# A change to a kernel

A Trainium2 kernel in raw Bass. Each change is traced through the code before it is run; then its result is given, and at the end why.

## The inputs

From the reference program:

~~~python
D_MODEL = 1024
BATCH = 1
SEQ = 512
DEPTH = 2
DEC_BATCH = 8
DEC_SEQ = 16
PAST_LEN = 128
CHUNK = 64
N_A = DEPTH // 2
N_B = DEPTH - N_A
GLA_HEADS = 4
GLA_DK = D_MODEL // 2 // GLA_HEADS
GLA_DV = D_MODEL // GLA_HEADS
GLA_RANK = 16
GLA_TAU = 16.0
GLA_BLOCK = 16
QK_W = GLA_HEADS * GLA_DK
V_W = GLA_HEADS * GLA_DV
GLA_IN = 2 * QK_W + 2 * V_W + GLA_RANK
ATT_HEADS = 16
ATT_KV_HEADS = 2
ATT_GROUP = ATT_HEADS // ATT_KV_HEADS
HEAD_DIM = D_MODEL // ATT_HEADS
KV_W = ATT_KV_HEADS * HEAD_DIM
WINDOW = 128
D_FF = 2816
CONV_W = 3
EPS = 1e-6
kernel_name = 'yoco_gla_swa_sink_convffn_stream_step'
_drawn_inputs = setup_inputs
def setup_inputs(seed: int = 0) -> dict:
    key = jax.random.key(seed)
    ks = jax.random.split(key, 32)
    f32 = jnp.float32
    def nrm(k, shape, scale=1.0):
        return jax.random.normal(k, shape, f32) * scale
    win_rows = min(WINDOW, PAST_LEN)
    return {
        'x_prompt': nrm(ks[0], (BATCH, SEQ, D_MODEL)),
        'x_sample': nrm(ks[1], (DEC_BATCH, DEC_SEQ, D_MODEL)),
        'state_gla': nrm(ks[2], (N_A, DEC_BATCH, GLA_HEADS, GLA_DK, GLA_DV)),
        'cache_k': nrm(ks[3], (DEC_BATCH, win_rows, ATT_KV_HEADS, HEAD_DIM)),
        'cache_v': nrm(ks[4], (DEC_BATCH, win_rows, ATT_KV_HEADS, HEAD_DIM)),
        'state_ffn_conv': nrm(ks[5], (DEPTH, DEC_BATCH, CONV_W - 1, 2 * D_FF)),
        'norm_mix': 1.0 + nrm(ks[6], (DEPTH, D_MODEL), 0.05),
        'norm_ffn': 1.0 + nrm(ks[7], (DEPTH, D_MODEL), 0.05),
        'norm_kv': 1.0 + nrm(ks[8], (D_MODEL,), 0.05),
        'norm_final': 1.0 + nrm(ks[9], (D_MODEL,), 0.05),
        'gla_w_in': nrm(ks[10], (N_A, D_MODEL, GLA_IN), D_MODEL ** -0.5),
        'gla_w_g2': nrm(ks[11], (N_A, GLA_RANK, QK_W), GLA_RANK ** -0.5),
        'gla_b_g2': nrm(ks[12], (N_A, QK_W), 0.1),
        'gla_g_onorm': 1.0 + nrm(ks[13], (N_A, GLA_DV), 0.05),
        'gla_w_out': nrm(ks[14], (N_A, V_W, D_MODEL), V_W ** -0.5),
        'w_kv': nrm(ks[15], (D_MODEL, 2 * KV_W), D_MODEL ** -0.5),
        'att_w_q': nrm(ks[16], (N_B, D_MODEL, ATT_HEADS * HEAD_DIM), D_MODEL ** -0.5),
        'att_sinks': nrm(ks[17], (N_B, ATT_HEADS), 1.0),
        'att_w_o': nrm(ks[18], (N_B, ATT_HEADS * HEAD_DIM, D_MODEL), (ATT_HEADS * HEAD_DIM) ** -0.5),
        'ffn_w_up': nrm(ks[19], (DEPTH, D_MODEL, 2 * D_FF), D_MODEL ** -0.5),
        'ffn_conv_w': nrm(ks[20], (DEPTH, CONV_W, 2 * D_FF), CONV_W ** -0.5),
        'ffn_conv_b': nrm(ks[21], (DEPTH, 2 * D_FF), 0.02),
        'ffn_w_down': nrm(ks[22], (DEPTH, D_FF, D_MODEL), D_FF ** -0.5),
    }
def setup_inputs(seed=0):
    import zlib
    import numpy as np
    out = dict(_drawn_inputs(seed))
    spreads = {}
    factors = {'att_sinks': 8.0, 'ffn_conv_b': 2.986}
    for name, (base, spread) in spreads.items():
        noise = np.random.default_rng([zlib.crc32(name.encode()), seed]).standard_normal(out[name].shape)
        drawn = base * np.exp(spread * noise) if base else spread * noise
        out[name] = __import__('jax').numpy.asarray(drawn.astype(out[name].dtype))
    for name, factor in factors.items():
        out[name] = (out[name] * factor).astype(out[name].dtype)
    return out
~~~

## The kernel

This version passes the check below. Parts that the changes do not touch are left out, as marked.

~~~python
from contextlib import ExitStack
import concourse.bass as bass
from concourse import mybir
ALU = mybir.AluOpType
ACT = mybir.ActivationFunctionType
AX = mybir.AxisListType
F32 = mybir.dt.float32
F32R = mybir.dt.float32r
BF16 = mybir.dt.bfloat16
D = 1024
SEQ = 512
NS, SL = 8, 16
T = SEQ + NS * SL
KT = D // 128
TT = T // 128
HALF = T // 2
# ... lines 17 to 21 left out
NIT = FT // 2
CW = SEQ + 2 + NS * (SL + 2)
CC = CW - 2
NH, HD, KVH, WIN, CH = 16, 64, 2, 128, 64
EPS = 1e-6
def build(nc, A, O):
    ctx = ExitStack()
    with ctx:
        top = [16512]
        def at(name, shape, dt, offset):
            return nc.alloc_sbuf_tensor_at(name, shape, dt, offset=offset)
# ... lines 33 to 45 left out
        def sem(name):
            return ctx.enter_context(nc.semaphore(name))
        x_area, xs_area = area(4 * KT * T), area(8 * KT * T)
        X = at("x_res", [128, KT, T], F32, x_area)
# ... lines 50 to 57 left out
        DH = at("d_hi", [128, 2, D], F32R, d_area)
        DL = at("d_lo", [128, 2, D], F32R, d_area + 8 * D)
        e_area = area(12 * KT * T)
        ident = sb("ident", [128, 128])
        ones = sb("ones", [128, 128])
        RB = sb("rstd_cols", [128, T])
        RT = sb("rstd_rows", [128, TT])
        ss_area = area(4 * T)
        SS = at("sum_sq", [128, T], F32, ss_area)
        NVEC = 54
        NW = sb("vectors", [128, NVEC])
        CWT = sb("conv_taps", [128, 4, 2 * FT])
# ... lines 70 to 77 left out
        SSH = sb("head_sq", [128, 20])
        RH = sb("head_rstd", [128, 20])
        EO = sb("even_odd", [128, 2])
# ... lines 81 to 85 left out
        NM = sb("neg_max", [128, 2, 4])
        SE = sb("sink_exp", [128, 2, 4])
        ES = sb("exp_sum", [128, 2, 4])
# ... lines 89 to 95 left out
        SQ = at("squares", [128, 2, T], F32, e_area + 12 * KT * T - 8 * T)
# ... lines 97 to 129 left out
        YHF = [at(f"gated_hi_last{j}", [128, T], F32R, fo[0] - size([128, 4, CC], F32) + 4 * CC * j) for j in range(2)]
        YLF = [at(f"gated_lo_last{j}", [128, T], F32R, fo[0] - size([128, 4, CC], F32) + 4 * CC * (2 + j)) for j in range(2)]
# ... lines 132 to 134 left out
        TLC = fb("tail_cols", [128, NIT, 4, 18])
        TLR = fb("tail_rows", [72, NIT, 128])
# ... lines 137 to 139 left out
        KCR = at("cache_k_rows", [128, NS, KVH, 2, HD], F32, e_area)
        P = at("probs", [128, 2, 4 * 3 * CH], F32, e_area)
        KTD = at("keys_cols", [128, KVH, SEQ], F32, e_area + 8192)
        VP = at("v_prompt", [128, TT - 1, KVH, HD], F32, e_area + 12288)
        QS = at("seq_queries", [128, NS, KVH, 4 * SL], F32, e_area + 14336)
        PTA = at("probs_cols_window", [128, 2, 512], F32, e_area + 18432)
        PTB = at("probs_cols_own", [128, 2, 512], F32, e_area + 22528)
        KCT = at("seq_keys_cols", [128, KVH, NS, WIN + SL], F32, e_area + 26624)
        QF = at("q_cols", [128, KT // 2, T // CH, 2, CH], F32, e_area + 35840)
        KD = at("keys_twice", [128, TT, KVH, 2, HD], F32, d_area)
        V4 = at("v_new_rows", [128, KVH, HD], F32, d_area + 5120)
# ... lines 151 to 158 stand in the diff
        s_const = sem("s_const")
        s_xin = [[sem(f"s_xin{t}_half{f}") for t in range(TT)] for f in range(2)]
        xsq_done = sem("xsq_done")
        s_raw = [sem("s_raw0"), sem("s_raw1")]
        s_draw = sem("s_draw")
        s_setup = sem("s_setup")
        full = sem("full")
        free = sem("free")
# ... lines 167 to 170 left out
        dlo = sem("dlo")
# ... lines 172 to 174 left out
        ss_done = sem("ss_done")
        rt_sq = sem("rt_sq")
        rstd = sem("rstd")
# ... lines 178 to 215 left out
        silu = sem("silu")
        y_done = sem("y_done")
        yh = sem("yh")
        yl = sem("yl")
        st_c = sem("st_c")
# ... lines 221 to 227 stand in the diff
        r_free = sem("r_free")
        v_free = sem("v_free")
        gated_r = sem("gated_r")
        s_out = sem("s_out")
        s_sink = sem("s_sink")
# ... lines 233 to 239 stand in the diff
        qz = sem("qz")
        a_sc = sem("a_sc")
        a_chain = sem("a_chain")
        a_sum = sem("a_sum")
        a_nm = sem("a_nm")
# ... lines 245 to 255 left out
        w_in = A["gla_w_in"][0]
# ... lines 257 to 259 left out
        pieces += [(A["gla_w_out"][0], 256 * n) for n in range(4)]
        later = {T_KV // 2: (A["w_kv"], 0)}
        later.update({T_AQ // 2 + n: (A["att_w_q"][0], 256 * n) for n in range(4)})
        later.update({T_AO // 2 + n: (A["att_w_o"][0], 256 * n) for n in range(4)})
        U_C, U_X, U_RS, U_GL, U_KQ, U_Z = 0, 1, 9, 10, 12, 20
        X_SLOTS, RS_SLOT, GL_SLOT = (2, 3, 0), 2, 1
        U_OT, U_WO = 24, 29
        FFN_UNITS = 6 + 12 * (NIT - 1) + 2 + KT
        U_KV = U_WO + KT + FFN_UNITS
        U_Q, U_KT, U_KC = U_KV + 4, U_KV + 8, U_KV + 10
        U_AO = U_KC + 6
        U_F = [U_WO + KT, U_AO + KT]
        U_Y = U_F[1] + FFN_UNITS
        XF = [KT, 4 * KT]
# ... lines 274 to 280 stand in the diff
        SC_B, TR_B, O_B, ST_B, VR_B = 2, 3, 5, (4, 6, 7), (0, 1)
        def group_end(n):
            if n < 0:
                return 2 * TT
            return min(2 * TT + (26 * (n + 1) + 7) // 15, GROUPS) if n < STEPS - TT else min(22 + n, GROUPS)
# ... lines 286 to 289 left out
        V_MIX, V_FFN, V_KV, V_FIN, V_ON, V_BG = 0, 16, 32, 40, 48, 50
        def unit(u, n=HALF):
# ... lines 292 to 296 left out
        def round_tile(act, n0, i=0, inc=1):
# ... lines 298 to 300 left out
            act.activation(WH[:, n0 % 4, :, :], WRAW[:, p0 % 2, :, half:half + 128],
                           ACT.Copy).then_inc(hi_done, inc)
# ... lines 303 to 308 left out
        def fm_tile(pe, n0, u0, i=0, wstep=4, ustep=4, fresh=None, release=False):
# ... lines 310 to 330 left out
        def tm_unit(pe, n0, u0, groups, i=0, fresh=None, release=False):
# ... lines 332 to 344 left out
        def stat_cols(pe, u, norm):
            pe.wait_ge(ss_done, (KT + 1) * norm)
# ... lines 347 to 352 left out
        def load_table(act, f):
            if tables[0]:
                act.wait_ge(s_table, tables[0])
            act.activation(TBL[:, :], eps[:, 0:1], f).then_inc(s_table, 1)
            tables[0] += 1
        def root_cols(act, u):
            act.wait_ge(full, u + 1)
            act.activation(halves(RB[:, :]), unit(u), ACT.Sqrt, bias=eps[:, 0:1], scale=1.0 / D).then_inc(rt_sq, 1)
# ... lines 361 to 363 left out
        SSF = sb("final_sums", [128, TT])
        TBL = sb("table_out", [128, 1])
        eps = EPSC = sb("eps", [128, 2])
        EV = sb("bands", [128, 4])
        assert top[0] <= 229344, top[0]
        def invert(v, count):
            v.wait_ge(rt_sq, count + 1)
            v.reciprocal(RB[:, :], RB[:, :]).then_inc(rstd, 1)
        def round_x(act, k, vec):
            act.activation(XH[:, k, :], X[:, k, :], ACT.Copy, scale=NW[:, vec + k:vec + k + 1]).then_inc(xh_done, 1)
        def rest_x(v, k, vec, base):
            v.wait_ge(xh_done, base + k + 1)
            v.scalar_tensor_tensor(out=XL[:, k, :], in0=X[:, k, :], scalar=NW[:, vec + k:vec + k + 1],
                                   in1=f32(XH[:, k, :]), op0=ALU.mult, op1=ALU.subtract).then_inc(xl_done, 1)
        def square_x(act, k, norm, k2=None, i=0):
            n = (KT + 1) * (norm - 1) + k
            if n:
                act.wait_ge(ss_done, n + 4 * i)
            x = X[:, k, :] if k2 is None else X[:, bass.ds(k2, 1), :].rearrange("p a t -> p (a t)")
            act.activation(SQ[:, k % 2, :], x, ACT.Square).then_inc(sq_done, 1)
# ... lines 384 to 405 left out
        def clear_sums(pool, norm):
            pool.wait_ge(full, STATS_READ[norm])
            pool.memset(SS[:, :], 0.0).then_inc(ss_done, 1)
        def add_squares(pool, k, norm, i=0):
            n = (KT + 1) * (norm - 1) + k
            pool.wait_ge(sq_done, KT * (norm - 1) + k + 1 + 4 * i)
            pool.wait_ge(ss_done, n + 1 + 4 * i)
            pool.tensor_tensor(SS[:, :], SS[:, :], SQ[:, k % 2, :], ALU.add).then_inc(ss_done, 1)
        def add_x(v, m, u0, i=0, ustep=12, inc=1):
            v.wait_ge(full, u0 + 1 + ustep * i)
            v.tensor_tensor(halves(X[:, m, :]), halves(X[:, m, :]), unit(u0), ALU.add).then_inc(free, inc)
        def fu(i0):
            return 0 if i0 == 0 else 6 + 12 * (i0 - 1)
        def fpos(first, last=False):
            if last:
                return [0, 1], list(range(4, 12)), [2, 3]
            return ([1, 3], None, [4, 5]) if first else ([0, 1], list(range(2, 10)), [10, 11])
        TAILS = (range(6), range(6, NIT))
        def ffn_pe(pe, L):
            t0, u0 = T_F[L], U_F[L]
            def up(js, us, base, i0, i, first):
                for j, u in zip(js, us):
                    fm_tile(pe, t0 + 4 * i0 + j, u0 + base + u, i, 4, 12, fresh=XLF[L] if first and j == 0 else None)
                    if first and j == 0:
                        stat_cols(pe, u0 + 2, NORM_F[L])
            def down(base, us, i0, i):
                for m, u in enumerate(us):
                    w = u0 + base + u
                    if m == 0:
                        pe.wait_ge(yl, 2 * (NIT * L + i0) + 2 + 2 * i)
                    pe.wait_ge(dlo, 4 * (NIT * L + i0) + m // 2 + 1 + 4 * i)
                    pe.wait_ge(free, w - 3 + 12 * i)
                    for k in range(2):
                        for a, (wt, y) in enumerate(((DH, YH), (DH, YL), (DL, YH))):
                            for f in range(2):
                                mm = pe.matmul(PS[:, 2 * (w % 4) + f, 0:HALF], wt[:, k, 128 * m:128 * m + 128],
# ... lines 442 to 464 stand in the diff
                b = fu(i0)
                up([0, 1], gu, b, i0, i, first)
                if final:
                    up([2, 3], vu, b, i0, i, first)
                if du:
                    down(b, du, i0 - 1, i)
                if not final:
                    up([2, 3], vu, b, i0, i, first)
            pe.wait_ge(s_str, 96 * (L + 1))
            pe.wait_ge(free, u0 - 3)
            for n in range(NIT):
                b = 2 * (u0 % 4) + n // 8
                pe.transpose(PS[:, b, 64 * (n % 8):64 * (n % 8) + 64], STR[:, n, :], ident[0:64, 0:64])
            for c in range(4):
                o = 64 * (NIT - 8) + 2 * FT * c
                mm = pe.transpose(PS[:, b, o:o + 2 * FT], CRAW[:, c, :], ident[0:2 * FT, 0:2 * FT])
            mm.then_inc(full, 1)
            step(0, 0, True)
# ... lines 483 to 497 stand in the diff
                w = u0 + u
                if first and j == 0:
                    invert(v, RC[NORM_F[L]])
                    v.wait_ge(rstd, RC[NORM_F[L]] + 1)
                    inc = 2
# ... lines 503 to 505 left out
                if j == 0 and not first:
                    v.wait_ge(tl_g, 2 * (NIT * L + i0) + 2 * i)
# ... lines 508 to 511 left out
                nb = SEQ - HALF
                v.tensor_tensor(UB[:, j, 2:2 + HALF], PS[:, b, 0:HALF], RB[:, 0:HALF], ALU.mult)
                v.tensor_tensor(UB[:, j, 2 + HALF:2 + SEQ], PS[:, b + 1, 0:nb], RB[:, HALF:SEQ], ALU.mult)
                v.tensor_tensor(UB[:, j, SEQ + 2:CW].rearrange("p (s c) -> p s c", s=NS)[:, :, 2:2 + SL],
                                PS[:, b + 1, nb:HALF].rearrange("p (s c) -> p s c", s=NS),
                                RB[:, SEQ:T].rearrange("p (s c) -> p s c", s=NS), ALU.mult).then_inc(free, inc)
            def tile_col(j, i0, i):
                return (FT if j >= 2 else 0) + j % 2 + 2 * i0 + 2 * i
            def conv_taps(j, i0, i):
# ... lines 521 to 523 left out
                v.scalar_tensor_tensor(out=CB[:, j, :], in0=UB[:, j, 1:1 + CC], scalar=CWT[:, 1, bass.ds(c, 1)],
                                       in1=CB[:, j, :], op0=ALU.mult, op1=ALU.add).then_inc(conv, 1)
                v.wait_ge(conv, 2 * n + 1 + 8 * i)
                v.scalar_tensor_tensor(out=CB[:, j, :], in0=UB[:, j, 2:2 + CC], scalar=CWT[:, 2, bass.ds(c, 1)],
                                       in1=CB[:, j, :], op0=ALU.mult, op1=ALU.add).then_inc(conv, 1)
            def gate(j, i0, i):
# ... lines 530 to 535 left out
                v.tensor_tensor(Y[:, j, SEQ:T].rearrange("p (s c) -> p s c", s=NS), a, b, ALU.mult).then_inc(y_done, 1)
            def rest_y(j, i0, i):
# ... lines 538 to 540 left out
                v.tensor_tensor(lo[:, :] if i0 == NIT - 1 else lo, Y[:, j, :], f32(hi[:, :] if i0 == NIT - 1 else hi),
                                ALU.subtract).then_inc(yl, 1)
            def rest_down(c, i0, i):
                v.wait_ge(dhi, 4 * (NIT * L + i0) + c + 1 + 4 * i)
                v.tensor_tensor(DL[:, :, 256 * c:256 * c + 256], DRAW[:, :, 256 * c:256 * c + 256],
                                f32(DH[:, :, 256 * c:256 * c + 256]), ALU.subtract).then_inc(dlo, 1)
# ... lines 547 to 565 left out
            def add_down(i0, i, du):
                for m, u in enumerate(du):
                    add_x(v, m, u0 + fu(i0) + u, i)
# ... lines 569 to 572 left out
            def step(i0, i):
                _, du, vu = fpos(False)
                gate_tiles(i0, i, False, True)
                add_down(i0, i, du)
                value_tiles(i0, i, vu, True, True)
            def first_step():
                gate_tiles(0, 0, True, True)
                for c in range(4):
                    rest_down(c, 0, 0)
                value_tiles(0, 0, fpos(True)[2], True, True)
            def last_step():
                _, du, vu = fpos(False, True)
# ... lines 585 to 590 stand in the diff
            v.tensor_copy(STC[:, 0:8, :].rearrange("p n c -> p (n c)"), PS[:, b, :])
            v.tensor_copy(STC[:, 8:NIT, :].rearrange("p n c -> p (n c)"), PS[:, b + 1, 0:64 * (NIT - 8)]).then_inc(st_c, 1)
            v.tensor_copy(CWT[:, :, :].rearrange("p c t -> p (c t)"),
                          PS[:, b + 1, 64 * (NIT - 8):64 * (NIT - 8) + 8 * FT]).then_inc(free, 1)
            v.wait_ge(st_c, L + 1)
            first_step()
            with v.Fori(0, NIT - 2) as i:
# ... lines 598 to 603 stand in the diff
                add_x(v, m, u0 + b + m)
                if 0 < m < 7 and nextvec is not None:
# ... lines 606 to 617 stand in the diff
                c = (FT if j >= 2 else 0) + j % 2 + 2 * i0 + 2 * i
                act.wait_ge(free, w + 1 + 12 * i)
                act.activation(CB[:, j, :], UB[:, j, 0:CC], ACT.Identity, scale=CWT[:, 0, bass.ds(c, 1)],
                               bias=CWT[:, 3, bass.ds(c, 1)]).then_inc(t0_done, 1)
            def do_silu(j, i0, i):
                act.wait_ge(conv, 8 * (NIT * L + i0) + 2 * j + 2 + 8 * i)
                act.activation(CB[:, j, :], CB[:, j, :], ACT.Silu).then_inc(silu, 1)
            def round_y(j, i0, i):
                act.wait_ge(y_done, 2 * (NIT * L + i0) + j + 1 + 2 * i)
                hi = YHF[j][:, :] if i0 == NIT - 1 else YH[:, j, :]
                act.activation(hi, Y[:, j, :], ACT.Copy).then_inc(yh, 1)
            def round_down(c, i0, i):
                act.activation(DH[:, :, 256 * c:256 * c + 256], DRAW[:, :, 256 * c:256 * c + 256],
                               ACT.Copy).then_inc(dhi, 1)
            def step(i0, i, first=False, ahead=True):
                final = i0 == NIT - 1
                gu, du, vu = fpos(first, final)
                b = fu(i0)
# ... lines 636 to 659 left out
                for c in range(4):
                    if c == 0:
                        act.wait_ge(s_draw, 16 * (n + 1) + 16 * i)
                    if du:
                        act.wait_ge(full, u0 + b + du[2 * c + 1] + 1 + 12 * i)
# ... lines 665 to 668 left out
            step(0, 0, True)
            with act.Fori(0, NIT - 2) as i:
                step(1, i)
            step(NIT - 1, 0, ahead=not last)
            b = fu(NIT - 1) + 12
# ... lines 674 to 680 stand in the diff
            def gather(jj, w, i0, i):
                pool.wait_ge(free, w + 1 + 12 * i)
                a = slice(2 * jj, 2 * jj + 2)
                to = TLC[:, bass.ds(i0 + i, 1), a, :].rearrange("p o a c -> p (o a) c")
                pool.tensor_tensor(to[:, :, 0:2], UB[:, a, SEQ:SEQ + 2],
                                   ones[:, 0:4].rearrange("p (a r) -> p a r", a=2), ALU.mult)
                pool.tensor_tensor(to[:, :, 2:18].rearrange("p a (s r) -> p a s r", s=NS),
                                   UB[:, a, SEQ + 2:CW].rearrange("p a (s c) -> p a s c", s=NS)[:, :, :, SL:SL + 2],
# ... lines 689 to 695 stand in the diff
            step(0, 0, True)
            with pool.Fori(0, NIT - 2) as i:
                step(1, i)
            step(NIT - 1, 0)
        def conv_loads(sp, L):
            for j in range(4):
                src = A["state_ffn_conv"][L].rearrange("s r (h n two c) -> (s r) h n two c", h=2, two=2, c=128)
                sp.dma_start(STR[16 * j:16 * j + 16, :, :], src[:, j // 2, :, j % 2, :]).then_inc(s_str, 16)
# ... lines 704 to 717 stand in the diff
                for q in range(2):
                    p0 = t0 // 2 + 2 * i0 + q
                    sp.wait_ge(lo_done, 2 * p0 - 2 + 4 * i)
                    src = A["ffn_w_up"][L].rearrange("(k p) n -> p k n", p=128)
                    sp.dma_start(WRAW[:, p0 % 2, :, :], src[:, :, bass.ds(q * DFF + 256 * i0 + 256 * i, 256)])\
                        .then_inc(s_raw[p0 % 2], 16)
                n = NIT * L + i0
                if n:
                    sp.wait_ge(dlo, 4 * n + 4 * i)
                sp.dma_start(DRAW[:, :, :], A["ffn_w_down"][L].rearrange("(t p) n -> p t n", p=128)
# ... lines 728 to 736 left out
        def att_sp(sp):
# ... lines 738 to 742 left out
            sp.wait_ge(s_tout, 128)
            for dup in range(2):
                for g in range(KVH):
                    sp.dma_start(KCR[:, :, g, dup, :], A["cache_k"][:, :, g, :].rearrange("s k d -> k s d")).then_inc(s_cache, 16)
            later_piece(sp, T_AQ // 2 + 2)
            sp.wait_ge(free, U_Q)
# ... lines 749 to 751 left out
            sp.dma_start(VC[:, :, :, :].rearrange("p s g d -> p s (g d)"),
                         A["cache_v"].rearrange("s k g d -> k s (g d)")).then_inc(s_vn, 16)
# ... lines 754 to 759 left out
            for s in range(NS):
                r = slice(SL * s, SL * s + SL)
                sp.dma_start(O["k_s"][s, WIN - SL:WIN], KD[r, TT - 1, :, 0, :]).then_inc(s_out, 16)
                sp.dma_start(O["v_s"][s, WIN - SL:WIN], V4[r, :, :]).then_inc(s_out, 16)
            sp.dma_start(O["k_p"][0], KD[:, TT - 2, :, 0, :]).then_inc(s_out, 16)
            sp.dma_start(O["v_p"][0], VP[:, TT - 2, :, :]).then_inc(s_out, 16)
# ... lines 766 to 780 left out
        def att_pe(pe):
            for j in range(2):
                tm_unit(pe, T_KV, U_KV + j, TMU[j], fresh=2 * KT if j == 0 else None)
            pe.wait_ge(ss_done, (KT + 1) * 2)
# ... lines 785 to 788 left out
            mm.then_inc(s_stat, 1)
# ... lines 790 to 792 left out
            mm.then_inc(s_stat, 1)
# ... lines 794 to 905 left out
            for n in range(1, NATT + 3):
                if n < NATT:
                    scores(n)
                if n == NATT + 1:
                    pe.wait_ge(lo_done, T_AO + 1)
                    pe.wait_ge(a_ex, NATT - 1)
                    pe.wait_ge(a_ol, 2 * HALF // CH)
# ... lines 913 to 959 left out
        def att_dve(v):
            v.wait_ge(rt_sq, RC[2] + 1)
            v.reciprocal(RT[:, :], RT[:, :]).then_inc(rstd, 1)
            v.wait_ge(rstd, RC[2] + 1)
            for j, groups in enumerate(TMU):
                u = U_KV + j
                v.wait_ge(full, u + 1)
                if j == 1:
                    v.wait_ge(rt_sq, RC[2] + 2)
# ... lines 969 to 981 left out
            v.wait_ge(s_tout, 128)
# ... lines 983 to 987 left out
            v.tensor_tensor(SKT[:, :], SKB[:, :], HB[:, :], ALU.mult).then_inc(sink_v, 1)
# ... lines 989 to 991 left out
            def maxima(n):
# ... lines 993 to 1004 left out
                v.tensor_reduce(m, sc, AX.X, ALU.max, negate=True).then_inc(a_chain, 1)
# ... lines 1006 to 1009 left out
            def normalise(n):
# ... lines 1011 to 1018 left out
                v.tensor_tensor(p, p, ES[:, b, :].rearrange("p (j k) -> p j k", k=1).to_broadcast([128, 4, w]), ALU.mult)                    .then_inc(a_p, 1)
# ... lines 1020 to 1031 left out
            v.reciprocal(RB[:, :], RB[:, :]).then_inc(rstd, 1)
            v.wait_ge(rstd, RC[2] + 2)
            for j in range(KT):
# ... lines 1035 to 1050 left out
                v.scalar_tensor_tensor(out=QF[:, j // 2, :, j % 2, :].rearrange("p (a c) q -> p a c q", a=2),
                                       in0=unit(u_q(j)).rearrange("p a (c q) -> p a c q", q=CH),
                                       scalar=HD ** -0.5, in1=RB[:, :].rearrange("p (a c q) -> p a c q", a=2, q=CH),
                                       op0=ALU.mult, op1=ALU.mult).then_inc(free, 1)
# ... lines 1055 to 1069 left out
        def att_act(act):
            load_table(act, ACT.Sqrt)
            act.wait_ge(s_stat, 1)
            act.activation(RT[:, :], PS[:, STAT_ROWS, 0:TT], ACT.Sqrt, bias=eps[:, 0:1], scale=1.0 / D).then_inc(rt_sq, 1)
            act.wait_ge(s_stat, 2)
            for f in range(2):
                mm = act.activation(RB[:, f * HALF:(f + 1) * HALF], PS[:, STAT_COLS + f, 0:HALF], ACT.Sqrt,
                                    bias=eps[:, 0:1], scale=1.0 / D)
            mm.then_inc(rt_sq, 1)
# ... lines 1079 to 1090 left out
            def exponentials(n):
# ... lines 1092 to 1096 left out
                for j in range(4):
                    c, y = (j % 2, j // 2) if n < NPR else (j // 2, j % 2)
                    act.activation(probs(n, w * j, w), PS[:, score_bank(n) + c, w * y:w * y + w], ACT.Exp,
                                   bias=NM[:, b, j:j + 1], accum_out=ES[:, b, j:j + 1])
                act.activation(SE[:, b, :], SE[:, b, :], ACT.Exp).then_inc(a_ex, 1)
            def to_sbuf(n):
# ... lines 1103 to 1106 left out
                if key_parts(n)[0]:
                    act.activation(PTA[:, b, :], PS[:, prob_bank(0), :], ACT.Copy).then_inc(a_pt, 1)
                else:
                    act.activation(PTB[:, b, 0:256], PS[:, prob_bank(1), 0:256], ACT.Copy).then_inc(a_pt, 1)
            def round_out(n):
                act.wait_ge(a_o, n + 1)
                i_, oh, _ = heads_out(n)
                act.activation(oh, i_, ACT.Copy).then_inc(a_oh, 1)
            act.wait_ge(full, U_KC + 2)
            for n in range(NATT + 4):
                if n >= 4:
                    round_out(n - 4)
                if 2 <= n < NATT + 2:
                    to_sbuf(n - 2)
                if n < NATT:
                    exponentials(n)
                if n == 2:
# ... lines 1124 to 1169 stand in the diff
        def vector_loads(act):
            vecs = ((0, A["norm_mix"].rearrange("l (k p) -> (l k) p", p=128)),
                    (16, A["norm_ffn"].rearrange("l (k p) -> (l k) p", p=128)),
                    (32, A["norm_kv"].rearrange("(k p) -> k p", p=128)),
                    (40, A["norm_final"].rearrange("(k p) -> k p", p=128)),
                    (48, A["gla_g_onorm"][0].rearrange("(k p) -> k p", p=128)),
                    (50, A["gla_b_g2"][0].rearrange("(k p) -> k p", p=128)))
            for r, v in vecs:
                act.dma_start(NRAW[r:r + v.shape[0], :], v).then_inc(s_const, 16)
        def front_sp(sp):
            xp = A["x_prompt"][0].rearrange("(t p) d -> p t d", p=128)
            xs = A["x_sample"].rearrange("s l d -> (s l) d")
            for f in range(2):
                c = slice(D // 2 * f, D // 2 * f + D // 2)
# ... lines 1184 to 1191 left out
            sp.dma_start(G2[0:RANK, :], A["gla_w_g2"][0]).then_inc(s_g2, 16)
            sp.wait_ge(free, U_X + KT)
            sp.dma_start(XSP, X[:, :, :]).then_inc(s_spill, 16)
# ... lines 1195 to 1199 left out
            def state_in(h):
                if h:
                    sp.wait_ge(s_sout, 16 * h)
                sp.dma_start(S0[:, :, :], A["state_gla"][0, :, h].rearrange("s p d -> p s d")).then_inc(s_s0, 16)
            def state_out(h):
                sp.wait_ge(st_done, 8 * h + 4)
                sp.dma_start(O["gla_s"][0, :, h].rearrange("s p d -> p s d"), S0[:, :, :]).then_inc(s_sout, 16)
            def last_state_out(h):
                sp.wait_ge(st_done, 8 * h + 8)
                sp.dma_start(O["gla_p"][0, 0, h], ST[:, :]).then_inc(s_pout, 16)
            p_vr = T_VR // 2
            for p in range(2, p_vr + 4):
                piece(p)
                if p == 2:
                    sp.dma_start(SKB[:, :], A["att_sinks"].to_broadcast([128, NH])).then_inc(s_sink, 16)
                    for o, c in (("k_s", "cache_k"), ("v_s", "cache_v")):
                        sp.dma_start(O[o][:, 0:WIN - SL], A[c][:, SL:WIN]).then_inc(s_out, 16)
# ... lines 1217 to 1230 left out
            sp.dma_start(X[:, :, :], XSP).then_inc(s_xback, 16)
# ... lines 1232 to 1236 left out
        def front_pool(pool):
            pool.memset(ident[:, :], 0.0).then_inc(s_setup, 1)
            pool.memset(ones[:, :], 1.0).then_inc(s_setup, 1)
# ... lines 1240 to 1271 left out
            for l, (v, ns, w) in enumerate(views):
                sup = w if l == 0 else 2 * w
                pool.affine_select(out=v, in_=v, compare_op=ALU.is_ge, fill=0.0, base=0,
                                   pattern=[[-sup, ns], [0, w]], channel_multiplier=1).then_inc(s_mask, 1)
# ... lines 1276 to 1279 left out
            for l, (v, ns, w) in list(enumerate(views))[1:]:
                pool.affine_select(out=v, in_=v, compare_op=ALU.is_ge, fill=0.0, base=w - 1,
                                   pattern=[[2 * w, ns], [0, w]], channel_multiplier=-1).then_inc(s_mask, 1)
# ... lines 1283 to 1300 left out
        def front_pe(pe):
            pe.wait_ge(s_setup, 7)
            pe.wait_ge(s_const, 16 * 6)
            pe.transpose(PS[:, 0, 0:NVEC], NRAW[:, :], ident[0:NVEC, 0:NVEC]).then_inc(full, 1)
# ... lines 1305 to 1324 left out
            for k in range(KT):
                if k + 3 < KT:
                    to_columns(k + 3)
                if k == KT - 1:
                    pe.wait_ge(free, U_X + 7)
                    pe.wait_ge(rstd, 2)
# ... lines 1331 to 1376 left out
        def front_dve(v):
            v.wait_ge(s_setup, 7)
            v.wait_ge(full, 1)
            v.tensor_copy(NW[:, :], PS[:, 0, 0:NVEC]).then_inc(free, 1)
            v.wait_ge(free, 1)
            for k in range(KT):
                x = x_columns(k)
                v.wait_ge(xh_done, k + 1)
                v.scalar_tensor_tensor(out=XL[:, k, :], in0=x, scalar=NW[:, V_MIX + k:V_MIX + k + 1],
                                       in1=f32(XH[:, k, :]), op0=ALU.mult, op1=ALU.subtract).then_inc(xl_done, 1)
                v.tensor_copy(X[:, k, :], x).then_inc(free, 1)
# ... lines 1388 to 1391 left out
                if k == 3:
                    v.tensor_reduce(EO[:, 0:1], EV[:, :], AX.X, ALU.add).then_inc(dve, 1)
                    v.wait_ge(dve, 1)
                    v.tensor_scalar(EO[:, 1:2], EO[:, 0:1], -1.0, 1.0, ALU.mult, ALU.add).then_inc(dve, 1)
                if k == 4:
                    v.wait_ge(xsq_done, 2 * TT)
                    v.tensor_tensor(RT[:, :], SSH[:, 0:TT], SSH[:, TT:2 * TT], ALU.add).then_inc(xsq_done, 1)
                    rest_tile(v, 2)
                if k == 5:
                    v.wait_ge(rt_sq, 1)
                    v.reciprocal(RT[:, :], RT[:, :]).then_inc(rstd, 1)
                    v.wait_ge(rstd, 1)
                    for t in range(TT):
                        mm = v.tensor_scalar(SS[:, 128 * t:128 * t + 128], ident[:, :], RT[:, t:t + 1], None, ALU.mult)
                    mm.then_inc(rstd, 1)
            rest_tile(v, 3)
            v.wait_ge(full, U_GL + 2)
            v.wait_ge(rt_sq, 2)
            v.tensor_tensor(halves(GLS[0:RANK, :]), PS[0:RANK, 2 * GL_SLOT:2 * GL_SLOT + 2, 0:HALF],
                            halves(RB[0:RANK, :]), ALU.mult).then_inc(free, 3)
# ... lines 1412 to 1492 left out
        def front_act(act):
            def squares(n):
# ... lines 1495 to 1498 left out
                act.activation(SQ[:, n % 2, 0:D // 2], XIN[:, t, D // 2 * f:D // 2 * f + D // 2], ACT.Square,
                               accum_out=SSH[:, n:n + 1]).then_inc(xsq_done, 1)
# ... lines 1501 to 1594 left out
        def gla_pe(pe):
            pe.wait_ge(s_mask, NMASK)
            def scores(n):
# ... lines 1598 to 1607 left out
                pe.transpose(PS[:, TR_B, 0:128], kr(s)[:, 128 * g:128 * g + 128], ident[:, :]).then_inc(tr_full, 1)
# ... lines 1609 to 1663 left out
        def gla_sums(v, h):
# ... lines 1665 to 1668 left out
            v.tensor_tensor_scan(B16[:, :], M16[:, :], LA[:, h, :], 0.0, ALU.mult, ALU.add).then_inc(cum, 1)
            v.tensor_tensor_scan(B128[:, :], M128[:, :], LA[:, h, :], 0.0, ALU.mult, ALU.add).then_inc(cum, 1)
# ... lines 1671 to 1681 left out
        def gla_operands(v, h):
# ... lines 1683 to 1685 left out
            v.tensor_tensor(qd(s), qd(s), QK[:, H + h, :], ALU.mult).then_inc(prep, 1)
# ... lines 1687 to 1701 left out
        def pool_kr(pool, h):
# ... lines 1703 to 1710 left out
            pool.tensor_tensor(kr(s)[:, SEQ:T].rearrange("p (s t) -> p s t", t=SL),
                               bs[:, :, SL - 1:SL].to_broadcast([128, NS, SL]), bs, ALU.subtract).then_inc(argk, 1)
        def pool_operands(pool, h):
# ... lines 1714 to 1716 left out
            pool.tensor_tensor(QI[:, s, :], QI[:, s, :], QK[:, H + h, 0:SEQ], ALU.mult).then_inc(prepp, 1)
# ... lines 1718 to 1733 left out
        def gla_exps(act, h):
# ... lines 1735 to 1751 left out
            act.activation(kr(s), kr(s), ACT.Exp, scale=c).then_inc(exps, 1)
        def gla_level_exps(act, h):
# ... lines 1754 to 1757 left out
            if s == 0:
                act.activation(LEV0[:, :, :], LEV0[:, :, :], ACT.Exp, scale=c).then_inc(expl, 1)
            else:
                act.activation(LEV1[:, :, :], LEV1[:, :, :], ACT.Exp, scale=c)
                act.activation(LEV1C[:, :], LEV1C[:, :], ACT.Exp, scale=c).then_inc(expl, 1)
        def gla_dve(v):
            def mask(n):
# ... lines 1765 to 1768 left out
                if g == TT - 1:
                    v.tensor_tensor(AT[:, n % 2, :], PS[:, SC_B, 0:128], MASK[:, 0, :], ALU.mult).then_inc(att, 1)
# ... lines 1771 to 1778 left out
            def after(n):
# ... lines 1780 to 1785 left out
                v.tensor_tensor(r, PS[:, O_B, 0:DV], r, ALU.mult).then_inc(og, 1)
                for x in range(4 if j == 0 else 1):
# ... lines 1788 to 1801 left out
                    else:
                        v.wait_ge(st_done, cnt)
                        v.scalar_tensor_tensor(out=ST[:, :], in0=ST[:, :], scalar=DEC[:, h % 2, j - 1:j],
                                               in1=PS[:, b, 0:DV], op0=ALU.mult, op1=ALU.add).then_inc(st_done, 1)
# ... lines 1806 to 1829 left out
        def gla_act(act):
            def keys(n):
# ... lines 1832 to 1834 left out
                if GO[n % TT] == TT - 1:
                    act.activation(KTK[:, 2 * (n % 2), :], PS[:, TR_B, 0:128], ACT.Copy, scale=EO[:, 0:1])
                    act.activation(KTK[:, 2 * (n % 2) + 1, :], PS[:, TR_B, 0:128], ACT.Copy,
                                   scale=EO[:, 1:2]).then_inc(kt_done, 1)
                else:
                    act.activation(KTK[:, 2 * (n % 2), :], PS[:, TR_B, 0:128], ACT.Copy).then_inc(kt_done, 1)
# ... lines 1841 to 1885 left out
        def _(pool):
            front_pool(pool)
            ffn_pool(pool, 0)
            clear_sums(pool, 2)
            for k in range(KT):
                add_squares(pool, k, 2)
            clear_sums(pool, 3)
            att_pool(pool)
            with pool.Fori(0, 2) as i:
# ... lines 1895 to 1900 stand in the diff
            ffn_act(act, 0, False, V_KV, 2)
            att_act(act)
            ffn_act(act, 1, True, None, None)
            final_act(act)
        @block.vector
        def _(v):
# ... lines 1907 to 1910 left out
            final_dve(v)
# ... lines 1912 to 1924 left out
def kernel(**inputs):
# ... lines 1926 to 1929 left out
    arrays, A, O = {}, {}, {}
    for name in INPUTS:
        a = np.ascontiguousarray(inputs[name])
        arrays[f"in_{name}_dram"] = a
        A[name] = nc.dram_tensor(f"in_{name}_dram", a.shape, mybir.dt.from_np(a.dtype), kind="ExternalInput").ap()
    for i, (name, shape) in enumerate(OUTPUTS):
        O[name] = nc.dram_tensor(f"out_{i}_dram", shape, F32, kind="ExternalOutput").ap()
# ... lines 1937 to 1939 left out
~~~

## The check

Each version is built for the chip and then run in the instruction-level simulator with its race detector on. The run must end, and the outputs must be finite and agree with the reference within bounds. A version can fail by a data race, a semaphore race, a deadlock, NaN or inf, wrong values, a read of memory that it has not written, or a refusal by the build. The simulator fills memory that was never written with NaN and refuses most reads of bytes that still belong to an earlier tile.

## Change 1, to the kernel above

~~~diff
--- before.py
+++ after.py
@@ -151,8 +151,7 @@
         VN = at("v_new", [SL, NS, KVH, HD], F32, d_area + 6144)
         VC = at("cache_v", [128, NS, KVH, HD], F32, DRAW_AREA)
         VS = at("v_shifted", [128, TT - 1, KVH, HD], F32, k_area)
-        NFB = at("norm_final_rows", [128, D], F32, xs_area + 4 * KT * T)
-        FSQ = at("final_squares", [128, D], F32, e_area + 12 * KT * T - 8 * T)
+        XN = at("x_normed", [128, KT, T], F32, xs_area + 4 * KT * T)
         YO = at("y_rows", [128, TT, D], F32, xs_area)
         PS = ctx.enter_context(nc.psum_tensor("ps", [128, 8, 512], F32))
         XSP = nc.dram_tensor("x_spill", [128, KT, T], F32, kind="Internal").ap()
@@ -221,7 +220,11 @@
         tl_g = sem("tl_g")
         s_str = sem("s_str")
         s_tout = sem("s_tout")
-        ysq = sem("ysq")
+        xn_done = sem("xn_done")
+        last_sq = sem("last_sq")
+        ss_part = sem("ss_part")
+        y_low = sem("y_low")
+        y_high = sem("y_high")
         s_stat = sem("s_stat")
         s_table = sem("s_table")
         vr_full = sem("vr_full")
@@ -233,7 +236,6 @@
         s_cache = sem("s_cache")
         s_vs = sem("s_vs")
         s_vn = sem("s_vn")
-        s_nfb = sem("s_nfb")
         s_y = sem("s_y")
         azero = sem("azero")
         sink_v = sem("sink_v")
@@ -274,7 +276,8 @@
         XLF = [KT, 4 * KT]
         NORM_F = [1, 3]
         RC = [0, 2, 3, 5, 6]
-        STATS_READ = [0, U_GL + 2, U_F[0] + 3, U_Q + 1]
+        STATS_READ = [0, U_GL + 2, U_F[0] + 3, U_Q + 1, U_F[1] + 3]
+        END_BANK = 2 * ((U_Y - 1) % 4) + 1
         GO = [TT - 1] + list(range(TT - 1))
         STEPS = H * TT
         GROUPS = 2 * STEPS
@@ -442,23 +445,29 @@
                                                y[:, k, f * HALF:(f + 1) * HALF],
                                                start=(k == 0 and a == 0), stop=(k == 1 and a == 2))
                     mm.then_inc(full, 1)
+            def tails(u0):
+                pe.wait_ge(tl_g, 2 * NIT * (L + 1))
+                for q, ns in enumerate(TAILS):
+                    u = u0 + q
+                    pe.wait_ge(free, u - 3)
+                    for j, n in enumerate(ns):
+                        mm = pe.transpose(PS[0:72, 2 * (u % 4) + j // 4, 128 * (j % 4):128 * (j % 4) + 128],
+                                          TLC[:, n, :, :].rearrange("p a b -> p (a b)"), ident[:, :])
+                    mm.then_inc(full, 1)
             def last_down(base):
                 n = NIT * (L + 1)
-                for ms, k in ((range(4), 0), (range(4), 1), (range(4, 8), None)):
-                    for m in ms:
-                        w = u0 + base + m
-                        pe.wait_ge(yl, 2 * n - (1 if k == 0 else 0))
-                        if k != 1:
-                            pe.wait_ge(dlo, 4 * (n - 1) + m // 2 + 1)
-                            pe.wait_ge(free, w - 3)
-                        for kk in ([k] if k is not None else [0, 1]):
-                            for a, (wt, y) in enumerate(((DH, YHF), (DH, YLF), (DL, YHF))):
-                                for f in range(2):
-                                    mm = pe.matmul(PS[:, 2 * (w % 4) + f, 0:HALF], wt[:, kk, 128 * m:128 * m + 128],
-                                                   y[kk][:, f * HALF:(f + 1) * HALF],
-                                                   start=(kk == 0 and a == 0), stop=(kk == 1 and a == 2))
-                        if k != 0:
-                            mm.then_inc(full, 1)
+                for m in range(KT):
+                    w = u0 + base + m
+                    pe.wait_ge(yl, 2 * n)
+                    pe.wait_ge(dlo, 4 * (n - 1) + m // 2 + 1)
+                    pe.wait_ge(free, w - 3)
+                    for k in range(2):
+                        for a, (wt, y) in enumerate(((DH, YHF), (DH, YLF), (DL, YHF))):
+                            for f in range(2):
+                                mm = pe.matmul(PS[:, 2 * (w % 4) + f, 0:HALF], wt[:, k, 128 * m:128 * m + 128],
+                                               y[k][:, f * HALF:(f + 1) * HALF],
+                                               start=(k == 0 and a == 0), stop=(k == 1 and a == 2))
+                    mm.then_inc(full, 1)
             def step(i0, i, first=False):
                 final = i0 == NIT - 1
                 gu, du, vu = fpos(first, final)
@@ -483,15 +492,13 @@
             with pe.Fori(0, NIT - 2) as i:
                 step(1, i)
             step(NIT - 1, 0)
-            last_down(fu(NIT - 1) + 12)
-            pe.wait_ge(tl_g, 2 * NIT * (L + 1))
-            for q, ns in enumerate(TAILS):
-                u = u0 + FFN_UNITS - 2 + q
-                pe.wait_ge(free, u - 3)
-                for j, n in enumerate(ns):
-                    mm = pe.transpose(PS[0:72, 2 * (u % 4) + j // 4, 128 * (j % 4):128 * (j % 4) + 128],
-                                      TLC[:, n, :, :].rearrange("p a b -> p (a b)"), ident[:, :])
-                mm.then_inc(full, 1)
+            b = fu(NIT - 1) + 12
+            if L == 0:
+                last_down(b)
+                tails(u0 + b + KT)
+            else:
+                tails(u0 + b)
+                last_down(b + 2)
         def ffn_dve(v, L, last, nextvec, nextx):
             t0, u0 = T_F[L], U_F[L]
             def evac(j, u, i, i0, first):
@@ -585,6 +592,14 @@
                 gate_tiles(NIT - 1, 0, False, not last)
                 value_tiles(NIT - 1, 0, vu, not last, False)
                 add_down(NIT - 1, 0, du)
+            def copy_tails(u0):
+                for q, ns in enumerate(TAILS):
+                    u = u0 + q
+                    v.wait_ge(full, u + 1)
+                    o = TLR[:, ns[0]:ns[-1] + 1, :].rearrange("p n c -> p (n c)")
+                    v.tensor_copy(o[:, 0:512], PS[0:72, 2 * (u % 4), :])
+                    v.tensor_copy(o[:, 512:128 * len(ns)], PS[0:72, 2 * (u % 4) + 1, 0:128 * len(ns) - 512])\
+                        .then_inc(free, 1)
             v.memset(UB[:, :, 0:2], 0.0)
             v.wait_ge(full, u0 + 1)
             b = 2 * (u0 % 4)
@@ -598,6 +613,9 @@
                 step(1, i)
             last_step()
             b = fu(NIT - 1) + 12
+            if last:
+                copy_tails(u0 + b)
+                b += 2
             for m in range(8):
                 if m == 7 and nextvec is not None:
                     rest_x(v, 6, nextvec, nextx)
@@ -606,12 +624,8 @@
                     rest_x(v, m - 1, nextvec, nextx)
             if nextvec is not None:
                 rest_x(v, 7, nextvec, nextx)
-            for q, ns in enumerate(TAILS):
-                u = u0 + FFN_UNITS - 2 + q
-                v.wait_ge(full, u + 1)
-                o = TLR[:, ns[0]:ns[-1] + 1, :].rearrange("p n c -> p (n c)")
-                v.tensor_copy(o[:, 0:512], PS[0:72, 2 * (u % 4), :])
-                v.tensor_copy(o[:, 512:128 * len(ns)], PS[0:72, 2 * (u % 4) + 1, 0:128 * len(ns) - 512]).then_inc(free, 1)
+            if not last:
+                copy_tails(u0 + b + KT)
         def ffn_act(act, L, last, nextvec, nextnorm):
             t0, u0 = T_F[L], U_F[L]
             def tap0(j, i0, i, w):
@@ -674,7 +688,9 @@
             for m in range(8 if nextnorm is not None else 0):
                 act.wait_ge(free, u0 + b + m + 1)
                 round_x(act, m, nextvec)
-            for m in range(8 if nextnorm is not None else 0):
+                if m >= 5:
+                    square_x(act, m - 5, nextnorm)
+            for m in range(3, 8 if nextnorm is not None else 0):
                 square_x(act, m, nextnorm)
         def ffn_pool(pool, L):
             u0 = U_F[L]
@@ -689,7 +705,7 @@
                                    ones[:, 0:4 * NS].rearrange("p (a s r) -> p a s r", a=2, s=NS), ALU.mult)\
                     .then_inc(tl_g, 1)
             def step(i0, i, first=False):
-                gu, du, vu = fpos(first)
+                gu, du, vu = fpos(first, i0 == NIT - 1)
                 b = fu(i0)
                 gather(0, u0 + b + gu[1], i0, i)
                 gather(1, u0 + b + vu[1], i0, i)
@@ -704,14 +720,12 @@
             sp.dma_start(CRAW[:, 0:3, :], A["ffn_conv_w"][L].rearrange("c (t p) -> t c p", p=128)).then_inc(s_str, 16)
             sp.dma_start(CRAW[:, 3, :], A["ffn_conv_b"][L].rearrange("(t p) -> t p", p=128)).then_inc(s_str, 16)
         def tail_stores(sp, L):
-            sp.wait_ge(free, U_F[L] + FFN_UNITS)
+            sp.wait_ge(free, U_F[L] + FFN_UNITS - (KT if L else 0))
             for j in range(4):
-                tail_store(sp, L, j)
-        def tail_store(sp, L, j):
-            for o, r in ((O["conv_p"][L, 0], slice(18 * j, 18 * j + 2)),
-                         (O["conv_s"][L].rearrange("s r c -> (s r) c"), slice(18 * j + 2, 18 * j + 18))):
-                sp.dma_start(o.rearrange("r (h n two c) -> r h n two c", h=2, two=2, c=128)[:, j // 2, :, j % 2, :],
-                             TLR[r, :, :]).then_inc(s_tout, 16)
+                for o, r in ((O["conv_p"][L, 0], slice(18 * j, 18 * j + 2)),
+                             (O["conv_s"][L].rearrange("s r c -> (s r) c"), slice(18 * j + 2, 18 * j + 18))):
+                    sp.dma_start(o.rearrange("r (h n two c) -> r h n two c", h=2, two=2, c=128)[:, j // 2, :, j % 2, :],
+                                 TLR[r, :, :]).then_inc(s_tout, 16)
         def ffn_sp(sp, L):
             t0 = T_F[L]
             def step(i0, i):
@@ -1124,46 +1138,82 @@
                     round_tile(act, T_AQ + 4 + KT - 1)
             square_and_resplit(act, T_AO, U_AO, 3, V_FFN + KT)
         def final_pe(pe):
-            for t in range(TT):
+            def turn(t, ks):
                 u = U_Y + t
-                pe.wait_ge(free, u - 3)
-                for k in range(KT):
+                for k in ks:
                     if t == 0:
-                        pe.wait_ge(free, U_Y - 2 - KT + k + 1)
+                        pe.wait_ge(xn_done, k + 1)
                     mm = pe.transpose(PS[:, 2 * (u % 4) + k // 4, 128 * (k % 4):128 * (k % 4) + 128],
-                                      X[:, k, 128 * t:128 * t + 128], ident[:, :])
-                mm.then_inc(full, 1)
+                                      XN[:, k, 128 * t:128 * t + 128], ident[:, :])
+                return mm
+            def sum_rows(src, bank, ts):
+                for t in ts:
+                    mm = pe.matmul(PS[:, bank, 400 + t:401 + t], src[:, 128 * t:128 * t + 128], ones[:, 0:1],
+                                   start=True, stop=True)
+                return mm.then_inc(s_stat, 1)
+            pe.wait_ge(free, U_Y - 3)
+            turn(0, range(KT - 1))
+            pe.wait_ge(free, U_Y - 2)
+            turn(1, range(KT - 1))
+            pe.wait_ge(ss_done, (KT + 1) * 3 + KT)
+            pe.wait_ge(free, U_Y)
+            sum_rows(SS, END_BANK, range(TT))
+            pe.wait_ge(last_sq, 1)
+            sum_rows(SQ[:, (KT - 1) % 2, :], END_BANK - 1, [0])
+            turn(0, [KT - 1]).then_inc(full, 1)
+            sum_rows(SQ[:, (KT - 1) % 2, :], END_BANK - 1, range(1, TT))
+            turn(1, [KT - 1]).then_inc(full, 1)
+            turn(2, range(KT)).then_inc(full, 1)
+            pe.wait_ge(rt_sq, RC[4] + TT)
+            turn(3, range(KT)).then_inc(full, 1)
+            pe.wait_ge(y_low, 1)
+            pe.wait_ge(y_high, 1)
+            turn(4, range(KT)).then_inc(full, 1)
         def final_act(act):
             load_table(act, ACT.Sqrt)
+            for m in range(KT):
+                act.wait_ge(free, U_Y - KT + m + 1)
+                if m < KT - 1:
+                    square_x(act, m, 4)
+                act.activation(XN[:, m, :], X[:, m, :], ACT.Copy, scale=NW[:, V_FIN + m:V_FIN + m + 1]).then_inc(xn_done, 1)
+            act.wait_ge(s_stat, 3)
+            act.activation(SSF[:, :], PS[:, END_BANK, 400:400 + TT], ACT.Identity, bias=eps[:, 0:1],
+                           scale=1.0 / D).then_inc(ss_part, 1)
+            act.wait_ge(ss_part, 1)
+            def root(t):
+                act.wait_ge(s_stat, 4 if t == 0 else 5)
+                act.activation(RT[:, t:t + 1], PS[:, END_BANK - 1, 400 + t:401 + t], ACT.Sqrt, bias=SSF[:, t:t + 1],
+                               scale=1.0 / D).then_inc(rt_sq, 1)
+            def rows_low(t):
+                act.wait_ge(rstd, RC[4] + t + 1)
+                act.wait_ge(full, U_Y + t + 1)
+                act.activation(YO[:, t, 0:512], PS[:, 2 * ((U_Y + t) % 4), :], ACT.Copy,
+                               scale=RT[:, t:t + 1]).then_inc(y_low, 1)
+            root(0)
+            rows_low(0)
+            for t in range(1, TT):
+                root(t)
+            for t in range(1, TT):
+                rows_low(t)
+        def final_dve(v):
+            v.wait_ge(ss_done, (KT + 1) * 3 + KT - 1)
+            v.wait_ge(free, U_Y)
+            v.tensor_tensor(SQ[:, (KT - 1) % 2, :], X[:, KT - 1, :], X[:, KT - 1, :], ALU.mult).then_inc(last_sq, 1)
             for t in range(TT):
-                u = U_Y + t
-                act.wait_ge(full, u + 1)
-                if t:
-                    act.wait_ge(ysq, t)
-                act.activation(FSQ[:, :], rows_unit(u), ACT.Square, accum_out=SSF[:, t:t + 1]).then_inc(ysq, 1)
-                act.wait_ge(ysq, t + 1)
-                act.activation(RT[:, t:t + 1], SSF[:, t:t + 1], ACT.Sqrt, bias=eps[:, 0:1], scale=1.0 / D).then_inc(rt_sq, 1)
-        def rows_unit(u):
-            return PS[:, 2 * (u % 4):2 * (u % 4) + 2, :].rearrange("p b c -> p (b c)")
-        def final_dve(v):
-            v.wait_ge(s_nfb, 16)
-            for t in range(TT):
-                u = U_Y + t
                 v.wait_ge(rt_sq, RC[4] + t + 1)
                 v.reciprocal(RT[:, t:t + 1], RT[:, t:t + 1]).then_inc(rstd, 1)
                 v.wait_ge(rstd, RC[4] + t + 1)
-                v.scalar_tensor_tensor(out=YO[:, t, :], in0=rows_unit(u), scalar=RT[:, t:t + 1], in1=NFB[:, :],
-                                       op0=ALU.mult, op1=ALU.mult).then_inc(free, 1)
+                v.wait_ge(full, U_Y + t + 1)
+                v.tensor_scalar(YO[:, t, 512:D], PS[:, 2 * ((U_Y + t) % 4) + 1, :], RT[:, t:t + 1], None,
+                                ALU.mult).then_inc(y_high, 1)
         def final_sp(sp):
             yp = O["y_p"][0].rearrange("(t p) d -> p t d", p=128)
             ys = O["y_s"].rearrange("s l d -> (s l) d")
-            sp.wait_ge(full, U_F[1] + fu(NIT - 1) + 12)
-            sp.dma_start(NFB[:, :], A["norm_final"].rearrange("(o n) -> o n", o=1).to_broadcast([128, D])).then_inc(s_nfb, 16)
+            tail_stores(sp, 1)
             for t in range(TT):
-                sp.wait_ge(free, U_Y + t + 1)
+                sp.wait_ge(y_low, t + 1)
+                sp.wait_ge(y_high, t + 1)
                 sp.dma_start(yp[:, t, :] if t < TT - 1 else ys, YO[:, t, :]).then_inc(s_y, 16)
-                if t < 4:
-                    tail_store(sp, 1, t)
             sp.wait_ge(s_y, 16 * TT)
             sp.wait_ge(s_tout, 2 * 128)
             sp.wait_ge(s_out, 16 * N_OUT)
@@ -1895,6 +1945,9 @@
                 for k in range(4):
                     add_squares(pool, k, 3, i)
             ffn_pool(pool, 1)
+            clear_sums(pool, 4)
+            for k in range(KT - 1):
+                add_squares(pool, k, 4)
         @block.scalar
         def _(act):
             front_act(act)
~~~

### Trace

1. Diff in order.
- Buffers: NFB and FSQ go; `XN` [128,8,640] sits at `xs_area + 4*KT*T`.
- Semaphores: `ysq` and `s_nfb` go; `xn_done`, `last_sq`, `ss_part`, `y_low`, `y_high` come.
- Constants: a fifth STATS_READ entry, and `END_BANK`.
- ffn_pe: tails become a function, `last_down` becomes a plain loop over m, and for L=1 tails precede it.
- ffn_dve: `copy_tails` moves the same way.
- ffn_act: squares 0 to 2 interleave with the rounding.
- ffn_pool: the last step uses `fpos(first, i0 == NIT - 1)`.
- tail_stores: the wait takes 8 units off `U_F[L] + FFN_UNITS` for L=1.
- final_pe, final_act, final_dve and final_sp are rewritten around column sums in PSUM columns 400 to 404.
- Pool block: `clear_sums(pool, 4)` and seven adds.

2. Numbers. FT is 22, NIT 11, HALF 320, T 640, TT 5, KT 8. FFN_UNITS is 6+120+2+8 = 136. U_F is [37, 197] and U_Y is 333. `fu(10)` is 114, so b is 126. For L=1 tails are units 323 and 324, and down units are 325 to 332. `END_BANK` is 2*(332%4)+1 = 1, so the sums use banks 1 and 0. Turns 0 to 4 are units 333 to 337, in banks 2/3, 4/5, 6/7, 0/1, 2/3.

3. Do tails before the last down deadlock? PE waits `tl_g` 44. Pool's last gathers wait for units 115 and 117 of the layer, since `vu` is now [2,3] in the last step, matching the value tiles of PE and DVE. Those evacuations come before `copy_tails` in DVE order. Tails also wait free 320 and 321, met by `add_down` of units 118 to 125 in the layer. DVE then waits full 324 and 325, copies, and adds units 325 to 332. PE's `last_down` waits `free, w - 3`, starting at 322. No cycle. The free counts keep unit order because DVE adds the tails first. For L=0, tails stay at units 134 and 135 of the layer.

4. Does the SP tail store read TLR too early? It waits free 197+136-8 = 325, which is met after unit 324's copy. The earlier layer's stores were awaited by `v.wait_ge(s_tout, 128)`. The final `s_tout` total stays 256. Closed.

5. Is the fourth norm counted right? `clear_sums(pool, 4)` waits full 200, which covers the statistics unit 199. `ss_done` goes 27 to 28 with the clear and to 35 after seven adds. ACT's square k waits 27+k; for k=2 that is 29, meaning add 0 is done and slot 0 is free. At k=6 it needs 33, which is add 4, the last user of slot 0. Pool's add k waits sq_done 24+k+1. PE waits (9)*3+8 = 35 before reading SS. This agrees.

6. DVE writes `SQ[:, 1, :]` with X7 squared after `ss_done` 34, which is clear plus adds 0 to 5. Add 5 is the last reader of slot 1, and square 6 uses slot 0. Its other wait, free 333, follows the last add_x. PE reads after `last_sq` 1. Ordered.

7. Does XN overwrite something live? XN m=0 waits free 326, so PE has finished unit 325, past every up projection in program order; PE's matmuls complete in order by the Trainium skill's TensorE page. YO takes 5*1024*4 = 20480 bytes, exactly 4*KT*T, so it ends where XN begins. The allocation lines of XH and XL in that area are left out. XN is written whole before PE reads it: turn 0 waits `xn_done` k+1 for each k, including 8 before column 7.

8. Do earlier squares overlay the last down's operands? SQ is the last 5120 bytes of e_area. YHF and YLF are placed at `fo[0] - size([128, 4, CC])`, and the lines that set `fo` are left out. UB, CB, Y, YH, YL, TLC, TLR, STR, STC and CRAW total roughly 55.7 KB against 56.3 KB before SQ, so the layout is compatible with SQ being separate. No fault is shown here.

9. Values. XN carries norm_final, so the row result needs only the reciprocal root. SSF is sum7/D + eps, and RT is sqrt(sq8/D + SSF). Each sum is `start=True, stop=True` on one column. A later start clears bits in the bank, not data, so columns stay intact. `rt_sq` RC[4]+t+1 and `rstd` RC[4]+t+1 keep their old pacing. Correct arithmetically.

10. Unit reuse by the turns. Turn 0 waits free 330, so unit 329 (banks 2/3) is read. Turn 1 waits 331, so unit 330 (banks 4/5) is read. Turn 2 comes after free 333. Turn 3 on banks 0/1 waits `rt_sq, RC[4] + TT`, so every root read of bank 0 is done; the SSF read of bank 1 precedes the roots via `ss_part`. Turn 4 on banks 2/3 waits `y_low` 1 and `y_high` 1. ACT reads the low bank and DVE the high bank of each unit, never the same bank. All closed.

11. The sums themselves: is bank 0 shared by two engines? PE runs `sum_rows(SQ[...], END_BANK - 1, [0])`, which raises s_stat from 3 to 4. It then runs `turn(0, [KT - 1])` into bank 3, then `sum_rows(SQ[...], END_BANK - 1, range(1, TT))` into bank 0, columns 401 to 404, raising s_stat to 5. ACT's `root(0)` waits `s_stat` 4, then reads `PS[:, END_BANK - 1, 400:401]`, also bank 0, on all 128 partitions.

12. Does anything hold PE's second group until root(0) has read? Between them PE waits only `xn_done` 8 for column 7, which ACT posted before root(0). PE has no wait on rt_sq until turn 3. Nothing holds root(0) until the group ends either; its wait is 4, not 5. So four PE writes and an ACT read lie unordered on one bank and all four quadrants. The columns differ, but the Trainium skill's PSUM page says a different address in the same bank × quadrant still collides, raises an error and spoils the read. A transpose between them gives no ordering, and its short time makes overlap likely.

13. Other pairs. The SSF read of bank 1 runs beside PE in bank 0 or 3: separate. Roots 1 to 4 wait s_stat 5, after the whole group. `rows_low(0)` reads bank 2 while PE writes bank 5 or 6/7: separate. `last_down` keeps one accumulation group per bank, with start at k=0, a=0.

14. Are the new waits live? ACT waits s_stat 3, fed by PE after ss_done 35 and free 333. PE waits last_sq, fed by DVE. `rows_low(0)` waits rstd and full 334, both fed without later ACT work. Turn 3 needs roots 1 to 4, which ACT issues after rows_low(0). No hang.

15. Weighing: counts, memory reuse and arithmetic hold as far as the printed lines show. The open fault is bank 0, where PE's sums for t=1 to 4 are not ordered against ACT's `root(0)`. It is a missing ordering on every schedule, though the bytes are disjoint, so a byte-only detector could miss it. The forecast is a data race, as a PSUM bank conflict.

Verdict before the run: it fails with a data race (chance of passing: 27 in 100).

### Result

The version failed with a data race.

~~~text
PsumBankConflict: PSUM bank conflict (core 0): Activation READ(ps) and the earlier PE WRITE(ps) both use PSUM bank 0, partitions 0-31, and nothing orders them: the earlier instruction is PE instruction #9737 and engine Activation is only synchronized with PE instructions through #9732.
Prior Instruction I-9814 :  PE Matmult out=[dt.float32@ps_set+404:[[4096, 128], [1, 1]]] in=[dt.float32@ones_59_set:[[128, 128], [1, 1]], dt.float32@squares_88_set+1152:[[1280, 128], [1, 128]]] start_tensor_calc=True stop_tensor_calc=True tile_size=(128, 128) tile_position=(0, 0)  update:S[s_stat]++1
Current Instruction I-2058 : ACT Activation wait:S[s_stat]>=4 out=[dt.float32@rstd_rows_61_set:[[5, 128], [1, 1]]] in=[dt.float32@ps_set+400:[[4096, 128], [1, 1]], dt.float32@final_sums_137_set:[[5, 128], [1, 1]], 0.0009765625, 0] func=ActivationFunctionType.Sqrt  update:S[rt_sq]++1
~~~

## Trying a fix

Steps 11 and 12 found it: I-9814, the `ps_set+404` matmul ending the group for `range(1, TT)`, and I-2058, `root(0)` reading column 400 after `s_stat` 4, share bank 0. The second group needs a wait on `root(0)`, which keeps row 0's early start.

~~~diff
--- before.py
+++ after.py
@@ -1162,4 +1162,5 @@
             sum_rows(SQ[:, (KT - 1) % 2, :], END_BANK - 1, [0])
             turn(0, [KT - 1]).then_inc(full, 1)
+            pe.wait_ge(rt_sq, RC[4] + 1)
             sum_rows(SQ[:, (KT - 1) % 2, :], END_BANK - 1, range(1, TT))
             turn(1, [KT - 1]).then_inc(full, 1)
~~~

`root(0)` raises `rt_sq` to 7 once it has read bank 0, so sums 1 to 4 now follow that read. Roots 1 to 4 already wait for `s_stat` 5, and turn 3 for all roots. No cycle arises: `root(0)` needs only `s_stat` 4, raised before the wait. No count or space changes. A hidden fault in the later turns, or in wrong values, remains the main risk, and a modest one. Chance of passing: 88 in 100.

The patched version passed the check.

The pass confirms that the added `rt_sq` wait cures the bank conflict: PE starts the sums for t=1 to 4 only after `root(0)` has read, and no wait cycle or later fault showed; the patched version was not run on a chip. Those sums, the rest of turn 1 and all of turn 2 now stand behind `root(0)`; only `turn(0, [KT - 1])`, in bank 3, can still run beside it. Raising the wait of `root(0)` to `s_stat` 5 would be another place.

## Why change 1 failed

The deciding rule, from the Trainium skill's PSUM page, is bank × quadrant, not address. Before the change, PE filled a unit's two banks and raised `full` once. ACT and DVE read afterwards, and the next use of those banks waited for `free`, which DVE raised last.

Not run on a chip; the PSUM page says an overlapping pair raises `PSUM_COLLISION` and mostly spoils the read, so a chip would be exposed too.

The trace in hindsight. The forecast was right, by the right cause, and steps 11 and 12 decided it.

Step 13 is false in two places. First, it says that the SSF read runs beside PE in "bank 0 or 3". In the failing version PE can also be in bank 5 (turn 1) and banks 6/7 (turn 2), since nothing from ACT's SSF read stops it before turn 3; those banks also differ from bank 1, so the conclusion stands. Second, it has `rows_low(0)` beside PE in "bank 5 or 6/7" only. That read waits for `full` 334, which `turn(0, [KT - 1])` raises before the sums for t=1 to 4, so PE can also be in bank 0. Bank 0 differs from bank 2, so that conclusion stands too. In the patched version PE cannot pass bank 3 before `root(0)`, but it can still be in bank 0 during `rows_low(0)`.

Step 7 overstates when it says that XN "is written whole before PE reads it": turn 0 reads block k once `xn_done` reaches k+1, while later blocks may still be unwritten. Each block is written before its own read, which is what the ordering needs.

Step 15's doubt about a byte-only detector is settled: this check reports the conflict by bank and partitions.

To carry over. When small sums for different tiles are packed into columns of one PSUM bank and a reader starts after the first, check that the later matmuls into the same bank and quadrants wait for the read, that the reader waits for the last of them instead, or that the two use different banks or quadrants; disjoint columns do not separate two engines.
